# A change to a kernel

A Trainium2 kernel in raw Bass. Each change is traced through the code before it is run; then its result is given, and at the end why.

## The inputs

From the reference program:

~~~python
D_MODEL = 1024
BATCH = 1
SEQ = 512
DEPTH = 2
HEAD_DIM = 64
N_TOK_HEADS = 12
TOK_W = N_TOK_HEADS * HEAD_DIM
N_MEM_HEADS = 4
MEM_W = N_MEM_HEADS * HEAD_DIM
MIX_W = TOK_W + MEM_W
N_MEM = 256
Q_BLOCK = 128
DECAY_LORA = 64
AAA_LORA = 64
GATE_LORA = 128
RWKV_SHIFT_W = 3 * TOK_W + DECAY_LORA + AAA_LORA + GATE_LORA
RWKV_IN_W = RWKV_SHIFT_W + MEM_W
FOX_IN_W = 4 * TOK_W + N_TOK_HEADS + MEM_W
N_EXPERTS = 64
TOP_K = 6
D_EXPERT = 256
D_SHARED = 256
ROUTED_SCALE = 2.5
EXPERT_BLOCK = 128
N_FOX_LAYERS = (DEPTH + 1) // 2
N_RWKV_LAYERS = DEPTH // 2
DEEPNORM_ALPHA = (2 * DEPTH) ** 0.25
DEEPNORM_BETA = (8 * DEPTH) ** -0.25
LN_EPS = 1e-5
GN_EPS = 64e-5
kernel_name = 'hybrid_fox_rwkv7_memxattn_moe_deepnorm'
~~~

The reference program's inputs, by name, type and shape:

~~~text
x: float32 [1, 512, 1024]
mem: float32 [1, 256, 1024]
mem_ln_g: float32 [1024]
mem_ln_b: float32 [1024]
w_mem_kv: float32 [1024, 512]
fox_w_in: float32 [1, 1024, 3340]
fox_b_f: float32 [1, 12]
rwkv_w_in: float32 [1, 1024, 2816]
rwkv_mu: float32 [1, 2560]
rwkv_w0: float32 [1, 768]
rwkv_w2: float32 [1, 64, 768]
rwkv_a0: float32 [1, 768]
rwkv_a2: float32 [1, 64, 768]
rwkv_g2: float32 [1, 128, 768]
rwkv_k_k: float32 [1, 768]
rwkv_k_a: float32 [1, 768]
rwkv_r_k: float32 [1, 12, 64]
rwkv_lnx_g: float32 [1, 768]
rwkv_lnx_b: float32 [1, 768]
w_out: float32 [2, 1024, 1024]
ln1_g: float32 [2, 1024]
ln1_b: float32 [2, 1024]
w_router: float32 [2, 1024, 64]
router_bias: float32 [2, 64]
w_exp_gate: float32 [2, 64, 1024, 256]
w_exp_up: float32 [2, 64, 1024, 256]
w_exp_down: float32 [2, 64, 256, 1024]
w_sh_gate: float32 [2, 1024, 256]
w_sh_up: float32 [2, 1024, 256]
w_sh_down: float32 [2, 256, 1024]
ln2_g: float32 [2, 1024]
ln2_b: float32 [2, 1024]
~~~

## The kernel

This version passes the check below. Parts that the changes do not touch are left out, as marked.

~~~python
from contextlib import ExitStack
import numpy as np
import concourse.bass as bass
from concourse import mybir
F32, BF16, F16, I32, U32 = mybir.dt.float32, mybir.dt.bfloat16, mybir.dt.float16, mybir.dt.int32, mybir.dt.uint32
ALU, ACT, AX = mybir.AluOpType, mybir.ActivationFunctionType, mybir.AxisListType
P = 128
D = 1024
T = 512
NT = T // P
KD = D // P
DEPTH = 2
HD = 64
NH = 12
NMH = 4
TOKW = NH * HD
MEMW = NMH * HD
NMEM = 256
E = 64
TOPK = 6
FE = 256
SLOTS = 64
PAIRS = E // 2
LEVELS = T // SLOTS
EXTRA = LEVELS - 1
RUN = 8
MAX_PASSES = PAIRS + T * TOPK // SLOTS
NOBODY = 4096
PASS_STEPS = 2
WSLOTS = 3
# ... lines 31 to 37 stand in the diff
ALPHA = (2 * DEPTH) ** 0.25
# ... lines 39 to 45 stand in the diff
    pass
class Chain:
    def __init__(self, eng, sem, start=0):
        self.eng, self.sem, self.n = eng, sem, start
    def inc(self, ins):
        ins.then_inc(self.sem, 1)
        self.n = self.n + 1
        return ins
    def __call__(self, ins):
        self.inc(ins)
        self.eng.wait_ge(self.sem, self.n)
class Phase(ExitStack):
    def __init__(self, nc):
        super().__init__()
        self.nc, self.sems = nc, []
    def sem(self, name):
        self.sems.append(self.nc.alloc_semaphore(name=name))
        return self.sems[-1]
    def __exit__(self, *what):
        if what[0] is None:
            self.nc.clear_and_free_semaphores(self.sems)
            self.nc.all_engine_barrier()
        return super().__exit__(*what)
def wait_from(eng, sem, value):
    if not (isinstance(value, int) and value <= 0):
        eng.wait_ge(sem, value)
def constants(K, scope):
    nc = K.nc
    def sb(name, shape, dt=F32):
        return scope.enter_context(nc.sbuf_tensor(name, shape, dt))
    K.ident = sb("ident", [P, P])
    K.before = sb("before", [P, P], BF16)
    K.ident16 = sb("ident16", [P, P], BF16)
    K.causal = sb("causal", [P, P], BF16)
    K.upto = sb("upto_f32", [P, P])
    K.ones = sb("ones_f32", [P, P])
    K.heads = sb("heads", [P, P])
    K.masks4 = sb("masks4", [P, 4 * P], BF16)
    K.level = sb("level", [P, 7, P], BF16)
    K.blocks = sb("blocks", [P, P // BW, BW], BF16)
    K.ones16 = sb("ones16", [P, P], BF16)
    K.iota_e = sb("iota_e", [P, E])
    K.iota_s = sb("iota_s", [P, LEVELS, 2, SLOTS], F16)
    K.even = sb("even", [P, MAX_PASSES // 2])
    K.iota_j = sb("iota_j", [P, TOPK])
    K.levels = sb("levels", [P, EXTRA])
    K.rev_e = sb("rev_e", [P, E])
    K.rev_col = sb("rev_col", [P, 1])
    K.rank_at = sb("rank_at", [P, E])
    K.is_sorted = sb("is_sorted", [P, 1])
    K.fixed_rank = sb("fixed_rank", [P, 1])
    K.e_col16 = sb("e_col16", [P, 1], BF16)
    K.slot_cols = sb("slot_cols", [P, NT, PAIRS, 4], BF16)
    K.rank = sb("rank", [P, NT, E])
    K.gates = sb("gates", [P, NT, TOPK])
    K.plan_pair = sb("plan_pair", [1, MAX_PASSES + 4], I32)
    K.plan_level = sb("plan_level", [1, MAX_PASSES + 4], I32)
    K.plan_slot = sb("plan_slot", [1, MAX_PASSES + 4], I32)
    K.plan_turn = sb("plan_turn", [1, MAX_PASSES + 4], I32)
    K.plan_end = sb("plan_end", [1, PAIRS], I32)
    K.plan_turns = sb("plan_turns", [1, 1], I32)
    K.plan_expert = sb("plan_expert", [1, E], I32)
    scratch = sb("iota_scratch", [P, T // 2], I32)
    K.constants_made = scope.enter_context(nc.semaphore("constants_made"))
    ranked = K.rank_at[:, 4:E].rearrange("p (i j k) -> p i j k", i=ROUNDS, k=2)
    def make(pool):
        step = Chain(pool, K.constants_made)
        step.inc(pool.memset(K.ident[:], 0.0))
        step.inc(pool.memset(K.before[:], 1.0))
        step.inc(pool.memset(K.ones16[:], 1.0))
        step.inc(pool.memset(K.ident16[:], 0.0))
        step.inc(pool.memset(K.causal[:], 0.0))
        step.inc(pool.memset(K.upto[:], 1.0))
        step.inc(pool.memset(K.ones[:], 1.0))
        step.inc(pool.memset(K.rank[:], -1.0))
        step(pool.memset(K.slot_cols[:], 0.0))
        step.inc(pool.affine_select(out=K.ident[:], in_=K.ident[:], compare_op=ALU.not_equal, fill=1.0, base=0,
                                    pattern=[[-1, P]], channel_multiplier=1))
        K.ident_made = step.n
        step.inc(pool.affine_select(out=K.ident16[:], in_=K.ident16[:], compare_op=ALU.not_equal, fill=1.0, base=0,
                                    pattern=[[-1, P]], channel_multiplier=1))
        step.inc(pool.affine_select(out=K.causal[:], in_=K.causal[:], compare_op=ALU.is_ge, fill=-1e30, base=0,
                                    pattern=[[-1, P]], channel_multiplier=1))
        step.inc(pool.affine_select(out=K.upto[:], in_=K.upto[:], compare_op=ALU.is_ge, fill=0.0, base=0,
                                    pattern=[[1, P]], channel_multiplier=-1))
        step.inc(pool.affine_select(out=K.before[:], in_=K.before[:], compare_op=ALU.is_ge, fill=0.0, base=-1,
                                    pattern=[[1, P]], channel_multiplier=-1))
        for dst, pattern, base, mult in (
                *((K.iota_s[:, l:l + 4, a, :], [[SLOTS // 2, 8], [1 - 2 * a, RUN], [RUN, 4]], SLOTS * l + (RUN - 1) * a, 0)
                  for l in range(0, LEVELS, 4) for a in range(2)),
# ... lines 136 to 142 stand in the diff
            made = scratch[:, 0:n]
            step(pool.iota(made, pattern=pattern, base=base, channel_multiplier=mult))
            if len(dst.shape) == 3:
                made = made.rearrange("p (l s) -> p l s", l=dst.shape[1])
            elif len(dst.shape) == 4:
                made = made.rearrange("p (i j k) -> p i j k", i=dst.shape[1], k=dst.shape[3])
            step(pool.tensor_copy(dst, made))
        step(pool.tensor_scalar(K.fixed_rank[:], K.is_sorted[:], float(2 * E), None, ALU.add))
        step(pool.tensor_scalar(K.is_sorted[:], K.is_sorted[:], float(FIXED), None, ALU.is_ge))
        step(pool.tensor_scalar(K.rev_e[:, 0:1], K.is_sorted[:], -1.0, 1.0, ALU.mult, ALU.add))
        step(pool.tensor_tensor(K.fixed_rank[:], K.fixed_rank[:], K.rev_e[:, 0:1], ALU.mult))
        n = PAIRS
        step(pool.iota(scratch[:, 0:n], pattern=[[0, n]], base=0, channel_multiplier=1))
        step(pool.memset(K.level[:, 6, :], 1.0))
        for lv in range(5, -1, -1):
            nb, w = P // (2 << lv), 2 << lv
            same = K.level[:, lv, :].rearrange("p (b w) -> p b w", w=w)
            step(pool.memset(K.level[:, lv, :], 1.0))
            step(pool.affine_select(out=same, in_=same, compare_op=ALU.is_ge, fill=0.0, base=0, pattern=[[-w, nb], [0, w]], channel_multiplier=1))
            step(pool.affine_select(out=same, in_=same, compare_op=ALU.is_ge, fill=0.0, base=w - 1, pattern=[[w, nb], [0, w]], channel_multiplier=-1))
        step(pool.tensor_copy(K.heads[:], K.level[:, 5, :]))
        step(pool.tensor_copy(K.blocks[:].rearrange("p b k -> p (b k)"), K.level[:, BW.bit_length() - 2, :]))
        for lv in range(6, -1, -1):
            below = K.level[:, lv - 1, :] if lv else K.ident[:]
            step(pool.tensor_tensor(K.level[:, lv, :], K.level[:, lv, :], below, ALU.subtract))
            step(pool.tensor_tensor(K.level[:, lv, :], K.level[:, lv, :], K.upto[:], ALU.mult))
        for q in range(4):
            step(pool.tensor_copy(K.masks4[:, q * P:(q + 1) * P], (K.upto if q % 2 else K.before)[:]))
        for t in range(NT):
            step(pool.tensor_copy(K.slot_cols[:, t, :, 0], scratch[:, 0:n]))
            step(pool.memset(K.slot_cols[:, t, :, 1], float(P * t - NOBODY)))
        K.all_made = step.n
    return make
class FirstPass:
    def __init__(self, K, L, scope):
        def sb(name, shape, dt):
            return scope.enter_context(K.nc.sbuf_tensor(f"first_{name}{L}", shape, dt, side="right"))
        def sem(name):
            return scope.enter_context(K.nc.semaphore(f"first_{name}{L}"))
        self.K = K
# ... lines 183 to 189 left out
        K = self.K
# ... lines 191 to 210 left out
        K = self.K
# ... lines 212 to 218 left out
class SharedExpert:
    def __init__(self, K, L):
        self.room, self.gate_room = ExitStack(), ExitStack()
        scope = self.room
        self.hidden = scope.enter_context(K.nc.sbuf_tensor(f"sh_h{L}", [P, 2, T], F32, side="right"))
        self.src = K.in_["w_sh_down"][L].rearrange("(j p) d -> p j d", p=P)
        self.first = FirstPass(K, L, self.room)
# ... lines 226 to 235 left out
    def load_down(self, eng, room):
        self.w = room.rearrange("p (j d) -> p j d", j=2)
        eng.dma_start(self.w, self.src).then_inc(self.loaded, 16)
def routed_experts_tables(K, L, shared):
    nc, X, XT, ident = K.nc, K.X, K.XT, K.ident
    B = K.banks
    with Phase(nc) as scope:
        def sb(name, shape, dt=F32):
            return scope.enter_context(nc.sbuf_tensor(f"{name}{L}", shape, dt))
        def sem(name):
            return scope.sem(f"route{L}_{name}")
        w_up = sb("w_up", [P, KD * FE])
        negexp = sb("negexp", [P, NT, E])
        score = sb("score", [P, NT, E])
        choose = sb("choose", [P, NT, E])
        top = sb("top", [P, NT, 8])
        top_at = sb("top_at", [P, NT, 8], U32)
        top_f = sb("top_f", [P, NT, 8])
        hot = sb("hot", [P, NT * TOPK, E], BF16)
        hot_w = sb("hot_w", [P, NT * TOPK, E])
        mask = sb("mask", [P, NT, E])
        mask16 = sb("mask16", [P, NT, E], BF16)
        place16 = sb("place16", [P, NT, E], BF16)
        moved16 = sb("moved16", [P, NT, E], BF16)
        placeT = sb("placeT", [E, T], BF16)
        key_row = sb("key_row", [E, E])
        key_col = sb("key_col", [E, 1])
        beaten_by = sb("beaten_by", [E, 1])
        move16 = sb("move16", [E, E], BF16)
        gsum = sb("gsum", [P, NT, 1])
        most = sb("most", [P, PAIRS, 1])
        over = sb("over", [P, PAIRS, EXTRA])
        n_extra = sb("n_extra", [P, PAIRS])
        ended = sb("ended", [P, PAIRS - 1])
        plan = sb("plan", [P, 4])
        end = sb("end", [P, PAIRS])
        turn = sb("turn", [P, MAX_PASSES // 2])
        sh_e = sb("sh_e", [P, 2, T])
        sh_h = shared.hidden
        up_loaded = sem("up_loaded")
# ... lines 276 to 282 stand in the diff
        sh_gated, sh_hidden = sem("sh_gated"), sem("sh_hidden")
        steps = sem("steps")
        with nc.Block() as block:
            @block.sync
            def _(sp):
# ... lines 288 to 295 stand in the diff
                shared.first.gather(pool, L)
            @block.tensor
            def _(pe):
                def shared_products(gu, j, blocks=range(KD)):
                    weights = w_up if gu else shared.gate
                    if blocks[0] == 0 and gu:
                        pe.wait_ge(up_loaded, 16)
                    elif blocks[0] == 0:
                        pe.wait_ge(shared.gate_loaded, 16)
                    for k in blocks:
                        last = pe.matmul(B[gu * 2 + j][:], weights[:, k * FE + j * P:k * FE + (j + 1) * P],
                                         XT[:, k, :], start=(k == 0), stop=(k == KD - 1))
                    if blocks[-1] == KD - 1:
                        last.then_inc(sh_gu, 1)
                shared_products(0, 0)
                shared_products(0, 1, range(0, 4))
                pe.wait_ge(mask_done, 1)
                for t in range(NT):
                    pe.matmul(B[6][0:E, t * P:(t + 1) * P], place16[:, t, :], K.ident16[:], start=True, stop=True)
                for t in range(NT):
                    pe.matmul(B[7][0:E, 0:1], mask16[:, t, :], K.ones16[:, 0:1], start=(t == 0), stop=(t == NT - 1))
                for t in range(NT):
                    last = pe.matmul(B[7][:, E:2 * E], K.ones16[:], mask16[:, t, :], start=(t == 0), stop=(t == NT - 1))
                last.then_inc(counted, 1)
                shared_products(0, 1, range(4, 7))
                pe.wait_ge(move_made, 1)
                for t in range(NT):
                    pe.matmul(B[4][:, t * E:(t + 1) * E], placeT[:, t * P:(t + 1) * P], move16[:], start=True, stop=True)
                pe.matmul(B[7][0:1, 2 * E:3 * E], K.e_col16[0:E, :], move16[:], start=True, stop=True).then_inc(moved, 1)
                shared_products(0, 1, range(7, 8))
                pe.wait_ge(mask_moved, 1)
                for t in range(NT):
                    for t0 in range(t + 1):
                        last = pe.matmul(B[5][:, t * E:(t + 1) * E], (K.before if t0 == t else K.ones16)[:],
                                         moved16[:, t0, :], start=(t0 == 0), stop=(t0 == t))
                for t in range(NT):
                    last = pe.matmul(B[5][:, NT * E:(NT + 1) * E], K.ones16[:], moved16[:, t, :],
                                     start=(t == 0), stop=(t == NT - 1))
                last.then_inc(ranked, 1)
# ... lines 335 to 350 left out
            def _(dve):
# ... lines 352 to 354 left out
                step(dve.tensor_scalar_add(negexp[:], negexp[:], 1.0))
                step(dve.reciprocal(score[:], negexp[:]))
                step(dve.tensor_tensor(choose[:], score[:], shared.bias[:].to_broadcast([P, NT, E]), ALU.add))
                for t in range(NT):
                    step(dve.max(top[:, t, :], choose[:, t, :]))
                    last = dve.max_index(top_at[:, t, :], top[:, t, :], choose[:, t, :])
                    step.inc(last)
                dve.wait_ge(steps, step.n)
                step(dve.tensor_copy(top_f[:], top_at[:]))
                hot4 = hot[:].rearrange("p (t j) e -> p t j e", t=NT)
                hotw4 = hot_w[:].rearrange("p (t j) e -> p t j e", t=NT)
                for t in range(NT):
                    step.inc(dve.tensor_tensor(hot4[:, t], top_f[:, t, 0:TOPK].unsqueeze(2).to_broadcast([P, TOPK, E]),
                                               K.iota_e[:].unsqueeze(1).to_broadcast([P, TOPK, E]), ALU.is_equal))
                dve.wait_ge(steps, step.n)
                for t in range(NT):
                    step.inc(dve.tensor_tensor(hotw4[:, t], hot4[:, t], K.iota_j[:].unsqueeze(2).to_broadcast([P, TOPK, E]), ALU.mult))
                dve.wait_ge(steps, step.n)
                with nc.allow_low_precision(reason="whole numbers up to 6 are exact in bfloat16"):
                    step(dve.tensor_reduce(place16[:], hotw4.rearrange("p t j e -> p t e j"), AX.X, ALU.add))
                dve.tensor_scalar(mask16[:], place16[:], 0.0, None, ALU.is_gt).then_inc(mask_done, 1)
                dve.wait_ge(counted, 1)
                step.inc(dve.tensor_copy(placeT[:], B[6][0:E, :]))
                step.inc(dve.scalar_tensor_tensor(key_row[:, FIXED:E], B[7][0:E, E + FIXED:2 * E], float(E), K.rev_e[0:E, FIXED:E], ALU.mult, ALU.add))
                step(dve.scalar_tensor_tensor(key_col[:], B[7][0:E, 0:1], float(E), K.rev_col[0:E, :], ALU.mult, ALU.add))
                step(dve.tensor_scalar(key_row[:, FIXED:E], key_row[:, FIXED:E], key_col[:], None, ALU.is_gt))
                step(dve.tensor_reduce(beaten_by[:], key_row[:, FIXED:E], AX.X, ALU.add))
                step(dve.scalar_tensor_tensor(beaten_by[:], beaten_by[:], K.is_sorted[0:E, :], K.fixed_rank[0:E, :], ALU.mult, ALU.add))
                dve.tensor_scalar(move16[:], K.rank_at[0:E, :], beaten_by[:], None, ALU.is_equal).then_inc(move_made, 1)
                def shared_gate(j):
                    dve.wait_ge(sh_exp, j + 1)
                    dve.tensor_tensor(sh_e[:, j, :], sh_e[:, j, :], B[j][:], ALU.mult).then_inc(sh_gated, 1)
                def shared_hidden(j):
                    dve.wait_ge(sh_gated, j + 1)
                    dve.wait_ge(sh_gu, 3 + j)
                    dve.tensor_tensor(sh_h[:, j, :], sh_e[:, j, :], B[2 + j][:], ALU.mult).then_inc(sh_hidden, 1)
                dve.wait_ge(moved, 1)
# ... lines 392 to 398 stand in the diff
                for t in range(NT):
                    step.inc(dve.scalar_tensor_tensor(K.rank[:, t, 0:E], B[5][:, t * E:(t + 1) * E], 1.0, mask[:, t, :], ALU.add, ALU.mult))
                dve.wait_ge(steps, step.n)
                step(dve.tensor_scalar_add(K.rank[:, :, 0:E], K.rank[:, :, 0:E], -1.0))
                shared.first.one_hot(dve)
                cnt = B[5][:, NT * E:(NT + 1) * E].rearrange("p (i a) -> p i a", a=2)
                step(dve.tensor_reduce(most[:, :, 0], cnt, AX.X, ALU.max))
                step(dve.tensor_tensor(over[:], most[:].to_broadcast([P, PAIRS, EXTRA]), K.levels[:].unsqueeze(1).to_broadcast([P, PAIRS, EXTRA]), ALU.is_gt))
                step(dve.tensor_reduce(n_extra[:], over[:], AX.X, ALU.add))
                step(dve.tensor_scalar_add(n_extra[:], n_extra[:], 1.0))
                step(dve.tensor_tensor_scan(end[:], n_extra[:], n_extra[:], 0.0, ALU.add, ALU.bypass))
                shared.first.index_rows(dve)
                step(dve.tensor_scalar(turn[:], K.even[:], end[:, PAIRS - 1:PAIRS], None, ALU.is_lt))
                step(dve.tensor_reduce(gsum[:, 0, :], turn[:], AX.X, ALU.add))
                step.inc(dve.tensor_copy(K.plan_turns[:], gsum[0:1, 0, :]))
                step(dve.scalar_tensor_tensor(gsum[:, 1, :], gsum[:, 0, :], 2.0, end[:, PAIRS - 1:PAIRS], ALU.mult, ALU.subtract))
                step(dve.tensor_scalar(end[:, PAD_PAIR:PAIRS], end[:, PAD_PAIR:PAIRS], gsum[:, 1, :], None, ALU.add))
                step.inc(dve.tensor_copy(K.plan_end[:], end[0:1, :]))
                number = K.slot_cols[:, 0, 0, 0:1]
                step(dve.tensor_tensor(ended[:], end[:, 0:PAIRS - 1], number.to_broadcast([P, PAIRS - 1]), ALU.is_le))
                step(dve.tensor_reduce(plan[:, 0:1], ended[:], AX.X, ALU.add))
                step(dve.tensor_reduce(plan[:, 3:4], ended[:, WSLOTS - 1:PAIRS - 1:WSLOTS], AX.X, ALU.add))
                step(dve.scalar_tensor_tensor(plan[:, 1:2], plan[:, 3:4], -float(WSLOTS), plan[:, 0:1], ALU.mult, ALU.add))
                step(dve.tensor_tensor(ended[:], ended[:], end[:, 0:PAIRS - 1], ALU.mult))
                step(dve.tensor_reduce(plan[:, 2:3], ended[:], AX.X, ALU.max))
                step(dve.tensor_tensor(plan[:, 2:3], number, plan[:, 2:3], ALU.subtract))
                dve.tensor_scalar_min(plan[:, 2:3], plan[:, 2:3], float(EXTRA)).then_inc(planned, 1)
                for t in range(NT):
                    step.inc(dve.tensor_tensor(hotw4[:, t], hot4[:, t], score[:, t, :].unsqueeze(1).to_broadcast([P, TOPK, E]), ALU.mult))
                dve.wait_ge(plan_turned, 1)
                for q, table in enumerate((K.plan_pair, K.plan_slot, K.plan_level, K.plan_turn)):
                    step.inc(dve.tensor_copy(table[:], B[4][0:1, q * P:q * P + MAX_PASSES + 4]))
                dve.wait_ge(steps, step.n)
                step(dve.tensor_reduce(K.gates[:], hotw4, AX.X, ALU.add))
                step(dve.tensor_reduce(gsum[:, :, 0], K.gates[:], AX.X, ALU.add))
                step(dve.reciprocal(gsum[:], gsum[:]))
                step(dve.tensor_scalar_mul(gsum[:], gsum[:], ROUTED_SCALE))
# ... lines 436 to 440 left out
def load_expert(K, sp, L, e, slot, a, m, third=None):
    name = ("w_exp_gate", "w_exp_up", "w_exp_down")[m]
    src = K.in_[name].rearrange("l e r c -> (l e) r c")[bass.ds(L * E + e, 1)]
    src = src.rearrange("e (p k) f -> p (e k f)", p=P)
    sp.dma_start(third[m][a] if slot == 2 else K.W[:, slot, a, m, :], src).then_inc((K.w_gate, K.w_up, K.w_dn)[m][slot], 16)
def expert_loop(K, L, shared, out=None, next_weights=None):
    nc, B, ident = K.nc, K.banks, K.ident
    with Phase(nc) as scope:
        def sb(name, shape, dt=F32):
            return scope.enter_context(nc.sbuf_tensor(f"{name}{L}", shape, dt))
        def sem(name):
            return scope.sem(f"experts{L}_{name}")
# ... lines 453 to 465 left out
        third = [[K.room[:, 0, :], K.room[:, 1, :]], [high[:, 0, :], high[:, 1, :]], [high[:, 2, :], high[:, 3, :]]]
# ... lines 467 to 478 left out
        def entry(eng, table, n, most):
            return eng.value_load(table[0:1, bass.ds(n, 1)] if not isinstance(n, int) else table[0:1, n:n + 1],
                                  min_val=0, max_val=most)
        def through(n, s):
            return 8 * (n - s) + 16
        def weights(w, a, m):
            return third[m][a] if w == 2 else K.W[:, w, a, m, :]
# ... lines 486 to 489 left out
        def loop(eng, body):
            for u in range(2):
                body(u, u)
            turns = eng.value_load(K.plan_turns[0:1, 0:1], min_val=PAIRS // 2, max_val=MAX_PASSES // 2)
# ... lines 494 to 582 left out
                last.then_inc(down_done, 1)
        def keep_y(eng, s, n, half):
            wait_from(eng, stored[s], through(n - 2, s))
            eng.wait_ge(down_done, 2 * n + 1 + half)
            dst = y[s][:, half * 512:half * 512 + 512]
            if half == 0:
                eng.activation(dst, B[5][:], ACT.Copy).then_inc(y_a, 1)
            else:
                eng.tensor_copy(dst, B[6][:]).then_inc(y_d, 1)
        def scatter(pool, s, n):
            value = held(pool, n + 1)
            pool.wait_ge(cleared, 1)
            pool.wait_ge(y_a, value)
            pool.wait_ge(y_d, value)
            pool.indirect_dma_start(out=K.y_rows, out_offset=bass.IndirectOffsetOnAxis(ap=row[s][:], axis=0),
                                    in_=y[s], in_offset=None,
                                    bounds_check=TOPK * T - 1, oob_is_err=False).then_inc(stored[s], 16)
        with nc.Block() as block:
            @block.sync
            def _(sp):
                def experts_of(i):
                    return [sp.value_load(K.plan_expert[0:1, bass.ds(2 * i + a, 1)] if not isinstance(i, int) else K.plan_expert[0:1, 2 * i + a:2 * i + a + 1],
                                          min_val=0, max_val=E - 1) for a in range(2)]
                def passes_through(i):
                    return sp.value_load(K.plan_end[0:1, bass.ds(i, 1)] if not isinstance(i, int) else K.plan_end[0:1, i:i + 1], min_val=1, max_val=MAX_PASSES)
                def refill(i, slot):
                    passes, experts = passes_through(i), experts_of(i + WSLOTS)
                    used, used2 = held(sp, passes), held(sp, passes * 2)
                    sp.wait_ge(gate_done, 1)
                    sp.wait_ge(gate_done, used)
                    for a in range(2):
                        load_expert(K, sp, L, experts[a], slot, a, 0, third)
                    sp.wait_ge(gate_up_done, 1)
                    sp.wait_ge(gate_up_done, used)
                    for a in range(2):
                        load_expert(K, sp, L, experts[a], slot, a, 1, third)
                    sp.wait_ge(down_done, 2)
# ... lines 620 to 628 stand in the diff
                        refill(turn * WSLOTS + u, u)
                for u in range(left):
                    refill(turns * WSLOTS + u, u)
                last_third = held(sp, passes_through(PAIRS - WSLOTS) * 2)
                sp.wait_ge(down_done, 2)
                sp.wait_ge(down_done, last_third)
                ending.load_early(sp)
                ending.load(sp)
            @block.gpsimd
            def _(pool):
                pool.memset(xg[1], 0.0).then_inc(cleared, 1)
                pool.wait_ge(cleared, 1)
                gather(pool, 1, 1)
                def one_pass(n, u):
                    read = held(pool, 2 * (n + 1))
                    pool.wait_ge(cleared, 1)
                    pool.wait_ge(x_turned, read)
                    gather(pool, u, n + 2)
                    scatter(pool, u, n)
                loop(pool, one_pass)
                turns = pool.value_load(K.plan_turns[0:1, 0:1], min_val=PAIRS // 2, max_val=MAX_PASSES // 2)
                all_stored, all_gathered = held(pool, turns * 16), held(pool, turns * 16 + 16)
                for s in range(2):
                    pool.wait_ge(cleared, 1)
                    pool.wait_ge(stored[s], all_stored)
                    pool.wait_ge(gathered[s], all_gathered)
                pool.memset(tok_f[0][:], 0.0).then_inc(ending.y_stored, 1)
            @block.tensor
            def _(pe):
                turn_x(pe, 0, 0)
                slot_rows(pe, 1, 1)
                def one_pass(n, u):
                    early = isinstance(n, int)
                    slot = None if early and n == 0 else entry(pe, K.plan_slot, n, WSLOTS - 1)
                    turn = 0 if early else entry(pe, K.plan_turn, n, PAIRS // WSLOTS)
                    def from_slot(w):
                        gate_up(pe, u, n, turn, w)
# ... lines 666 to 687 left out
                turns = pe.value_load(K.plan_turns[0:1, 0:1], min_val=PAIRS // 2, max_val=MAX_PASSES // 2)
# ... lines 689 to 724 left out
    shared.room.close()
class Combination:
    def __init__(self, K, L, scope, shared, out, next_weights, room):
        def sem(name):
            return scope.sem(f"combine{L}_{name}")
        self.K, self.shared, self.out, self.next_weights = K, shared, out, next_weights
        self.rows = K.arena.rearrange("p (t j d) -> p t j d", t=NT, j=TOPK)
        self.y = K.y_rows.rearrange("(j t p) d -> t p j d", j=TOPK, p=P)
        self.diagonal = room[:, 0, :].rearrange("p (t j q) -> p t j q", t=NT, j=BY_TENSOR)
        self.down_room = room[:, 3, :]
# ... lines 735 to 738 left out
        self.ln = LayerNorm(K, scope, f"ln2_{L}", K.in_["ln2_g"][L:L + 1, :], K.in_["ln2_b"][L:L + 1, :],
                            room[:, 1:3, :].rearrange("p a n -> p (a n)"))
# ... lines 741 to 746 left out
    def load(self, sp):
        K, ln = self.K, self.ln
        sp.wait_ge(self.y_stored, 1)
        for t in range(NT):
            sp.dma_start(self.rows[:, t, BY_VECTOR:TOPK], self.y[t][:, BY_VECTOR:TOPK]).then_inc(self.loaded_t[t], 16)
            sp.dma_start(self.rows[:, t, 0:BY_VECTOR], self.y[t][:, 0:BY_VECTOR]).then_inc(self.loaded_v[t], 16)
# ... lines 753 to 757 left out
    def products(self, pe):
        B, shared = self.K.banks, self.shared
# ... lines 760 to 771 left out
        for t in range(NT):
            pe.wait_ge(self.loaded_t[t], 16)
            for half in range(2):
                for j in range(BY_TENSOR):
                    last = pe.matmul(B[2 * t + half][:], self.diagonal[:, t, j, :],
                                     self.rows[:, t, BY_VECTOR + j, half * 512:(half + 1) * 512],
# ... lines 778 to 783 left out
    def sums(self, dve):
        K, X, B = self.K, self.K.X, self.K.banks
        step = Chain(dve, self.added)
        for t in range(NT):
            dve.tensor_scalar_mul(X[:, t, :], X[:, t, :], ALPHA).then_inc(self.scaled, 1)
        for t in range(NT):
            dve.wait_ge(self.loaded_v[t], 16)
            dve.wait_ge(self.scaled, t + 1)
            for j in range(BY_VECTOR):
                step(dve.scalar_tensor_tensor(X[:, t, :], self.rows[:, t, j, :], K.gates[:, t, j:j + 1], X[:, t, :],
                                              ALU.mult, ALU.add))
            for half in range(2):
                dve.wait_ge(self.summed, 2 * t + half + 1)
                x = X[:, t, half * 512:(half + 1) * 512]
                step.inc(dve.tensor_tensor(x, x, B[2 * t + half][:], ALU.add))
# ... lines 799 to 803 left out
        K = self.K
# ... lines 805 to 814 left out
class LayerNorm:
    def __init__(self, K, scope, name, g, b, room=None):
        nc = K.nc
        self.src = (g, b)
        if room is not None:
            self.g, self.b = room[:, 0:D], room[:, D:2 * D]
# ... lines 821 to 834 left out
    def normalize(self, dve, x, t):
        step = Chain(dve, self.steps, t * 3)
# ... lines 837 to 843 left out
        ins = dve.scalar_tensor_tensor(x, x, self.mv[:, 0:1], self.g[:], ALU.subtract, ALU.mult)
# ... lines 845 to 854 left out
        self.K, self.banks = K, banks
# ... lines 856 to 882 left out
    def __init__(self, K, scope, name, src, dst, n_tiles, n_blocks=KD, n_banks=4):
        self.n_banks = n_banks
        self.K, self.dst, self.n_tiles, self.n_blocks, self.src = K, dst, n_tiles, n_blocks, src
# ... lines 886 to 916 left out
def fox_layer(K, L, j, make_constants):
    nc, B, arena = K.nc, K.banks, K.arena
# ... lines 919 to 933 left out
    room = arena[:, at[0] - NT * D:at[0]]
    NM = NMEM // P
    M = room[:, 0:NM * D].rearrange("p (t d) -> p t d", t=NM)
    MT = room[:, NM * D:NM * D + KD * NMEM].rearrange("p (k t) -> p k t", k=KD)
    w_in = K.in_["fox_w_in"][j].rearrange("(p k) n -> p k n", k=KD)
    mem_room = ExitStack()
    K.k_memT = mem_room.enter_context(nc.sbuf_tensor("k_memT", [P, NMH // 2, NMEM], F32, side="right"))
    c_parts = mem_room.enter_context(nc.sbuf_tensor("c_parts", [P, NH // 2, T], BF16, side="right"))
    K.v_mem = mem_room.enter_context(nc.sbuf_tensor("v_mem", [P, NMEM // P, MEMW], F32, side="right"))
    with Phase(nc) as scope:
        def sb(name, shape, dt=F32):
            return scope.enter_context(nc.sbuf_tensor(name, shape, dt))
        def sem(name):
            return scope.sem(f"foxin_{name}")
        NB = 4
        wc = [K.room[:, s, :].rearrange("p (k n) -> p k n", k=KD) if s < 2 else sb(f"foxw{s}", [P, KD, WC])[:] for s in range(NB)]
        wf = sb("foxwf", [P, KD, NH])
        bf = sb("foxbf", [NH, 1])
        fl = room[0:NH, NM * D:NM * D + T]
# ... lines 953 to 1107 left out
    pairs = [("tok", i) for i in range(NH // 2)] + [("mem", i) for i in range(NMH // 2)]
    with ExitStack() as scope:
        w_out = OutWeights(K, scope, L)
        with Phase(nc) as att_scope:
            att = attention(K, L, att_scope, pairs, dict(qT=qT, kT=kT, v=v, sgT=sgT, qmT=qmT, probT=probT, prob=prob, bias=c_parts), w_out)
            with nc.Block() as block:
                @block.sync
                def _(sp):
                    att.sync(sp)
                @block.gpsimd
                def _(pool):
                    att.gpsimd(pool)
                @block.tensor
                def _(pe):
                    att.tensor(pe)
                @block.scalar
                def _(act):
                    att.scalar(act)
                @block.vector
                def _(dve):
                    att.vector(dve)
        mem_room.close()
        shared = SharedExpert(K, L)
        output_projection(K, L, w_out, shared)
    return shared
class BlockSolver:
    def __init__(self, K, sems, name, heads):
        self.K, self.heads, self.name = K, heads, name
        self.rows = (heads.stop - heads.start) * NT * BLOCKS
        self.stored, self.loaded, self.steps, self.right_steps, self.solved = (
            sems.sem(f"solver_{x}{name}") for x in ("stored", "loaded", "steps", "right_steps", "solved"))
        self.parts = 1
    def take_room(self, scope, n_room=None):
        def sb(n, size):
            return scope.enter_context(self.K.nc.sbuf_tensor(f"solver_{n}{self.name}", [P, size], F32, side="right"))
        size = BW * BW
# ... lines 1144 to 1150 stand in the diff
            sp.dma_start(self.K.blocks_in[self.heads, :, b].rearrange("h c r k -> r (h c) k"),
                         self.diag[BW * b:BW * b + BW, self.heads].rearrange("p h c k -> p (h c) k")).then_inc(self.stored, 16)
    def load(self, sp):
        sp.wait_ge(self.stored, 16 * BLOCKS)
        sp.dma_start(self.n, self.K.blocks_in[self.heads].rearrange("h c b r k -> (h c b) r k")).then_inc(self.loaded, 16)
    def store(self, sp):
        sp.wait_ge(self.solved, self.parts)
        for i, h in enumerate(range(self.heads.start, self.heads.stop)):
            sp.dma_start(self.K.blocks_out[:, :, :, h, :].rearrange("c b r k -> (c b) r k"),
                         self.w[i * NT * BLOCKS:(i + 1) * NT * BLOCKS]).then_inc(self.K.solved_stored, 16)
    def solve(self, eng):
        return self.solve_columns(eng, self.steps, self.term, 0, BW)
    def solve_left(self, eng):
        return self.solve_columns(eng, self.steps, self.term, 0, RIGHT_AT)
    def solve_right(self, eng):
        return self.solve_columns(eng, self.right_steps, self.right_term, RIGHT_AT, BW)
    def solve_columns(self, eng, steps, term_room, first, end):
        step = Chain(eng, steps)
        n, w = self.n, self.w
        step(eng.memset(w[:, :, first:end], 0.0))
        step(eng.memset(self.w_flat[:, first * (BW + 1):(end - 1) * (BW + 1) + 1:BW + 1], 1.0))
        eng.wait_ge(self.loaded, 16)
        for t in range(end - 1, 0, -1):
            at = max(t, first)
            shape = [self.rows, t, end - at]
            term = term_room[:, 0:t * (end - at)].rearrange("q (r k) -> q r k", r=t)
            step(eng.tensor_tensor(term, n[:, 0:t, t:t + 1].to_broadcast(shape), w[:, t:t + 1, at:end].to_broadcast(shape), ALU.mult))
            last = eng.tensor_tensor(w[:, 0:t, at:end], w[:, 0:t, at:end], term, ALU.add)
            if t > 1:
                step(last)
            else:
                last.then_inc(self.solved, 1)
            yield
class Bases:
    def __init__(self, K, R, sems):
        self.K, self.R = K, R
# ... lines 1187 to 1204 left out
def attention(K, L, scope, pairs, d, w_out, solvers=None, bases=None, first_chunk=None):
    nc, B = K.nc, K.banks
    def sb(nm, shape, dt=F32):
        return scope.enter_context(nc.sbuf_tensor(f"att{L}_{nm}", shape, dt))
    def sem(nm):
        return scope.sem(f"att{L}_{nm}")
# ... lines 1211 to 1221 left out
        sem(n) for n in ("scored", "maxed", "exped", "inverted", "normed", "turned", "kept", "weighed", "out"))
# ... lines 1223 to 1251 left out
    def tensor(pe):
        def scores(n):
# ... lines 1254 to 1259 left out
            if kind == "tok":
                for rows, bank in halves:
                    pe.matmul(bank[:, 0:w], d["qT"][rows, i, t * P:(t + 1) * P], d["kT"][rows, i, 0:w],
                              start=True, stop=False, skip_group_check=True)
                for rows, bank in halves:
                    pe.matmul(bank[:, 0:w], K.ones16[rows, :], d["bias"][rows, i, 0:w], start=False, stop=False, skip_group_check=True)
                for rows, bank in halves:
                    pe.matmul(bank[:, t * P:(t + 1) * P], K.ident16[:], K.causal[:], start=False, stop=True, skip_group_check=True).then_inc(scored, 1)
            else:
                for rows, bank in halves:
                    pe.matmul(bank[:, 0:w], d["qmT"][rows, i, t * P:(t + 1) * P], K.k_memT[rows, i, :], start=True, stop=True).then_inc(scored, 1)
# ... lines 1271 to 1333 left out
        step = Chain(dve, steps)
# ... lines 1335 to 1388 left out
class LateOutWeights:
# ... lines 1390 to 1393 left out
        self.K = K
# ... lines 1395 to 1397 left out
    def load_two(self, eng, k):
        room, at = (self.last_two, k - 6) if k >= 6 else (self.first_six, k)
        eng.dma_start(room[:, at:at + 2, :], self.src[:, k:k + 2, :]).then_inc(self.loaded[k], 16)
    def part(self, k, n):
        room, at = (self.last_two, k - 6) if k >= 6 else (self.first_six, k)
        return room[:, at, n * 512:(n + 1) * 512]
# ... lines 1404 to 1408 left out
def output_projection(K, L, w_out, shared, tiles_ready=0):
    nc, B, X = K.nc, K.banks, K.X
    with Phase(nc) as scope:
# ... lines 1412 to 1419 left out
        with nc.Block() as block:
            @block.sync
            def _(sp):
# ... lines 1423 to 1425 left out
                for slot, a, m in free:
                    load_expert(K, sp, L, 2 * slot + a, slot, a, m)
                if later:
                    sp.wait_ge(made, 2 * (NT - tiles_ready))
                for slot, a, m in later:
                    load_expert(K, sp, L, 2 * slot + a, slot, a, m)
# ... lines 1432 to 1498 left out
    nc, B, arena = K.nc, K.banks, K.arena
# ... lines 1500 to 1555 left out
class RwkvWeights:
    def __init__(self, K, scope, R, j):
# ... lines 1558 to 1561 left out
        self.I, self.R, self.j = K.in_, R, j
        self.src = K.in_["rwkv_w_in"][j].rearrange("(p k) n -> p k n", k=KD)
        self.tiles = [carve(P, KD * P).rearrange("p (k n) -> p k n", k=KD) for s in range(WBUFS)]
        R.w2a2, R.lo, self.rows = carve(P, TOKW), carve(P, T), carve(N_VEC, P)
# ... lines 1566 to 1571 left out
    def begin(self, sp):
        I, j = self.I, self.j
# ... lines 1574 to 1579 left out
        for src, o in vectors:
            sp.dma_start(self.rows[o:o + src.shape[0], :], src).then_inc(self.small, 16)
        sp.dma_start(self.R.w2a2[0:64, :], I["rwkv_w2"][j]).then_inc(self.small, 16)
        sp.dma_start(self.R.w2a2[64:128, :], I["rwkv_a2"][j]).then_inc(self.small, 16)
def rwkv_inputs(K, R, j, weights, qmT, solvers, sems):
    nc, B = K.nc, K.banks
    with ExitStack() as scope:
        def sb(name, shape, dt=F32):
            return scope.enter_context(nc.sbuf_tensor(f"rin_{name}", shape, dt))
        def sem(name):
            return sems.sem(f"rin_{name}")
# ... lines 1591 to 1626 left out
        with nc.Block() as block:
# ... lines 1628 to 1640 left out
            def _(pe):
# ... lines 1642 to 1689 left out
                pe.transpose(B[0][:, 0:N_VEC], weights.rows, K.ident[0:N_VEC, 0:N_VEC]).then_inc(vec_t, 1)
# ... lines 1691 to 1733 left out
            def _(act):
                def keep_diagonal(i):
                    act.wait_ge(diag_made, i + 1)
                    for e in range(2):
                        for b in range(BLOCKS):
                            rows = slice(BW * b, BW * b + BW)
                            last = act.activation(diag[rows, 2 * i + e], diag_bank(i, e)[rows].rearrange("p (c t) -> p c t", c=NT)[:, :, rows], ACT.Copy)
# ... lines 1741 to 1790 left out
            def _(dve):
# ... lines 1792 to 1804 left out
                def sums(i):
# ... lines 1806 to 1809 left out
                    for c in range(NT):
                        w = ew[s][:, c * P:(c + 1) * P]
                        step.inc(dve.tensor_tensor_scan(Sx[s][:, c, 1:P + 1], w, w, 0.0, ALU.add, ALU.bypass))
                    dve.wait_ge(steps, step.n)
                    middle, end = Sx[s][:, :, P // 2], Sx[s][:, :, P]
                    step.inc(dve.tensor_scalar_mul(mid[s][:, 0, :], middle, C0))
                    step.inc(dve.tensor_scalar_mul(mid[s][:, 1, :], middle, -C0))
# ... lines 1817 to 1856 left out
def rwkv_chunks(K, R, j, bases, solvers, attend, w_out):
    nc, B = K.nc, K.banks
    with Phase(nc) as scope:
        def sb(name, shape, dt=F32):
            return scope.enter_context(nc.sbuf_tensor(f"rck_{name}", shape, dt))
        def sem(name):
            return scope.sem(f"rck_{name}")
# ... lines 1864 to 1985 left out
        room = [0]
        def carve(shape):
            n = int(np.prod(shape))
            room[0] += n
            return K.room_flat[:, room[0] - n:room[0]].rearrange("p (a b) -> p a b", a=shape[0])
# ... lines 1991 to 1993 left out
        dev, sq = (solvers[s].w_room[:, 0:TILES * P] for s in range(2))
        S = [solvers[s].w_room[:, TILES * P:TILES * (P + HD)].rearrange("p (i d) -> p i d", i=TILES) for s in range(2)]
# ... lines 1996 to 2359 left out
def shared_state(nc, scope, ins):
    def sb(name, shape, dt=F32):
        return scope.enter_context(nc.sbuf_tensor(name, shape, dt))
    def sem(name):
        return scope.enter_context(nc.semaphore(name))
    K = Names()
    K.nc, K.in_ = nc, ins
    K.banks = [scope.enter_context(nc.psum_tensor(f"bank{i}", [P, 512], F32)) for i in range(8)]
    K.X = sb("X", [P, NT, D])
    K.XT = sb("XT", [P, KD, T])
    K.Xk = K.X[:].rearrange("p t (q k) -> p t k q", k=KD)
    K.W = sb("W", [P, 2, 2, 3, KD * FE])
    K.arena = K.W[:].rearrange("p a b c d -> p (a b c d)")
    K.room = sb("room", [P, 2, KD * FE])
    K.room_flat = K.room[:].rearrange("p a n -> p (a n)")
    K.k_kept = nc.dram_tensor("k_kept", [P, NMH // 2, NMEM], F32).ap()
    K.v_kept = nc.dram_tensor("v_kept", [P, NMEM // P, MEMW], F32).ap()
    K.mem_stored, K.mem_back = sem("mem_stored"), sem("mem_back")
    K.x_rows = nc.dram_tensor("x_rows", [T, D], F32).ap()
    K.y_rows = nc.dram_tensor("y_rows", [TOPK * T, D], F32).ap()
    K.blocks_in = nc.dram_tensor("blocks_in", [NH, NT, BLOCKS, BW, BW], F32).ap()
    K.blocks_out = nc.dram_tensor("blocks_out", [NT, BLOCKS, BW, NH, BW], F32).ap()
    K.solved_stored = sem("solved_stored")
    K.w_gate = [sem(f"w_gate{s}") for s in range(WSLOTS)]
    K.w_up = [sem(f"w_up{s}") for s in range(WSLOTS)]
    K.w_dn = [sem(f"w_dn{s}") for s in range(WSLOTS)]
    K.x_stored, K.out_stored = sem("x_stored"), sem("out_stored")
    return K
def decoder_trunk(nc, ins, out):
    with ExitStack() as scope:
        K = shared_state(nc, scope, ins)
        make_constants = constants(K, scope)
        for L in range(DEPTH):
# ... lines 2393 to 2396 left out
            K.w_base = [L * 32 * len(range(s, PAIRS, WSLOTS)) for s in range(WSLOTS)]
# ... lines 2398 to 2419 left out
~~~

## The check

Each version is built for the chip and then run in the instruction-level simulator with its race detector on. The run must end, and the outputs must be finite and agree with the reference within bounds. A version can fail by a data race, a semaphore race, a deadlock, NaN or inf, wrong values, a read of memory that it has not written, or a refusal by the build. The simulator fills memory that was never written with NaN and refuses most reads of bytes that still belong to an earlier tile. The race detector takes semaphore waits and drains, with what follows from them, as order. Queue order serves between TensorE's matmuls and transposes, except in the row-tile case below; on another engine it does not order a compute instruction's write after an earlier compute instruction's read, whatever the distance. It also counts as data races, when nothing orders them, two engines on one PSUM bank and 32-partition quadrant, reads included; two matmuls from different row tiles of one tiling mode into one bank and quadrant; and two Pool instructions in which different Q7 cores both read or both write the same 16 partitions, the cores being counted from each operand's start partition. A wait on an engine's compute instruction covers its earlier compute instructions. Most reads of SBUF or PSUM bytes last written under another tensor's name are refused, padding included.

## Change 1, to the kernel above

~~~diff
--- before.py
+++ after.py
@@ -31,7 +31,7 @@
 PAD_PAIR = PAIRS // 2
 BY_VECTOR = 2
 BY_TENSOR = TOPK - BY_VECTOR
-FIXED = 2 * WSLOTS
+FIXED = 4
 ROUNDS = 5
 HALF = (PAIRS - 2) // ROUNDS // 2
 ROUTED_SCALE = 2.5
@@ -39,7 +39,7 @@
 LN_EPS = 1e-5
 BW = 32
 BLOCKS = P // BW
-RIGHT_AT = 24
+RIGHT_AT = 28
 RIGHT_TERM = 128
 GN_EPS = 64e-5
 class Names:
@@ -136,7 +136,7 @@
                 (K.even[:], [[2, MAX_PASSES // 2]], 0, 0), (K.iota_e[:], [[1, E]], 0, 0), (K.iota_j[:], [[1, TOPK]], 1, 0),
                 (K.levels[:], [[SLOTS, EXTRA]], SLOTS, 0), (K.rev_e[:], [[-1, E]], E - 1, 0), (K.rev_col[:], [[0, 1]], E - 1, -1),
                 (K.e_col16[:], [[0, 1]], 0, 1), (K.is_sorted[:], [[0, 1]], 0, 1),
-                *((ranked[:, :, HALF * h:HALF * h + HALF, :], [[2, ROUNDS], [2 * ROUNDS, HALF], [1, 2]], 2 * (ROUNDS * HALF - 1) * (1 - h), 0)
+                *((ranked[:, :, HALF * h:HALF * h + HALF, :], [[2, ROUNDS], [2 * ROUNDS, HALF], [1, 2]], 2 * ROUNDS * HALF * (1 - h), 0)
                   for h in range(2)),
                 (K.rank_at[:, 0:FIXED], [[1, FIXED]], 2 * E, 0)):
             n = int(np.prod(dst.shape[1:]))
@@ -276,7 +276,7 @@
         negexp_done = sem("negexp")
         mask_done = sem("mask")
         counted, move_made, moved, mask_moved = sem("counted"), sem("move_made"), sem("moved"), sem("mask_moved")
-        ranked = sem("ranked")
+        ranked, experts_ranked = sem("ranked"), sem("experts_ranked")
         sh_gu = sem("sh_gu")
         planned, plan_turned = sem("planned"), sem("plan_turned")
         sh_exp = sem("sh_exp")
@@ -288,8 +288,10 @@
                 sp.dma_start(w_up[:], K.in_["w_sh_up"][L].rearrange("(p k) f -> p (k f)", k=KD)).then_inc(up_loaded, 16)
                 for slot, a, m in LAST_PLACES:
                     load_expert(K, sp, L, 2 * slot + a, slot, a, m)
+                sp.wait_ge(experts_ranked, 1)
                 for a in range(2):
-                    load_expert(K, sp, L, 4 + a, 2, a, 0, [[K.room[:, 0, :], K.room[:, 1, :]]])
+                    e = sp.value_load(K.plan_expert[0:1, FIXED + a:FIXED + a + 1], min_val=0, max_val=E - 1)
+                    load_expert(K, sp, L, e, 2, a, 0, [[K.room[:, 0, :], K.room[:, 1, :]]])
                 sp.wait_ge(K.x_stored, 16 * NT * (L + 1))
             @block.gpsimd
             def _(pool):
@@ -392,7 +394,7 @@
                 at = B[4][:, 0:NT * E].rearrange("p (t e) -> p t e", t=NT)
                 step(dve.tensor_scalar(mask[:], at, 0.0, None, ALU.is_gt))
                 dve.tensor_copy(moved16[:], mask[:]).then_inc(mask_moved, 1)
-                step.inc(dve.tensor_copy(K.plan_expert[:], B[7][0:1, 2 * E:3 * E]))
+                dve.tensor_copy(K.plan_expert[:], B[7][0:1, 2 * E:3 * E]).then_inc(experts_ranked, 1)
                 with nc.allow_low_precision(reason="multiples of 512 up to 2560 are exact in bfloat16"):
                     step.inc(dve.tensor_scalar(K.slot_cols[:, :, :, 2:4], at.rearrange("p t (i a) -> p t i a", a=2), float(T), -float(T), ALU.mult, ALU.add))
                 dve.wait_ge(ranked, 1)
@@ -620,9 +622,10 @@
                     sp.wait_ge(down_done, used2)
                     for a in range(2):
                         load_expert(K, sp, L, experts[a], slot, a, 2, third)
+                third_pair = experts_of(WSLOTS - 1)
                 for m in range(1, 3):
                     for a in range(2):
-                        load_expert(K, sp, L, 4 + a, 2, a, m, third)
+                        load_expert(K, sp, L, third_pair[a], 2, a, m, third)
                 turns, left = divmod(PAIRS - WSLOTS, WSLOTS)
                 with sp.Fori(0, turns) as turn:
                     for u in range(WSLOTS):
@@ -1144,7 +1147,7 @@
         self.n_room = sb("n", size)[:] if n_room is None else n_room
         self.w_room = sb("w", size + size // 4 + RIGHT_TERM)[:]
         self.w_flat, self.term = self.w_room[0:self.rows, 0:size], self.w_room[0:self.rows, size:size + size // 4]
-        self.right_term = self.w_room[0:self.rows, size + size // 4 - RIGHT_TERM // 2:size + size // 4 + RIGHT_TERM]
+        self.right_term = self.w_room[0:self.rows, size + size // 4:size + size // 4 + RIGHT_TERM]
         self.n, self.w = (x.rearrange("q (r k) -> q r k", r=BW) for x in (self.n_room[0:self.rows], self.w_flat))
     def pass_blocks(self, sp):
         for b in range(BLOCKS):
~~~

### Trace

1. The diff, in order.
- `FIXED` goes from 6 to 4. It reaches `rank_at`, `is_sorted`, `fixed_rank` and the `key_row` columns.
- `RIGHT_AT` goes from 24 to 28, which moves the column split of `BlockSolver`.
- The iota base for `ranked` at h=0 goes from 2*(15-1)=28 to 2*5*3=30.
- New semaphore `experts_ranked`.
- In the routing phase SP waits for it, loads `plan_expert[4]` and `[5]`, then issues the gate DMAs into `K.room`.
- DVE's `plan_expert` copy increments `experts_ranked` instead of `steps`.
- In `expert_loop`, `third_pair = experts_of(2)` replaces experts 4 and 5 for m=1,2.
- `right_term` starts at `size + size // 4` and is 128 wide instead of 192.

2. Does `rank_at` still name each rank once? HALF = 30//5//2 = 3, and `ranked` covers columns 4..63 as 5x6x2 = 60. At h=1 the values are 2i+10j+k with base 0, which gives 0..29 once each. At h=0 they are 30..59. Columns 0..3 get 128..131 from `[[1, FIXED]], 2 * E`. Previously columns 4 and 5 (values 28, 29) were overwritten, leaving 58 ranks for 58 sorted experts. Now 60 ranks meet 60 sorted experts. All 64 columns are written, and the scratch use of 30 and 4 elements fits 256.

3. The expert side. `fixed_rank` becomes p+128, and `is_sorted` becomes p>=4. The factor in `rev_e[:, 0:1]` is 1-is_sorted, so partitions 0..3 hold 128..131 and the rest hold 0. Column 0 of `rev_e` is spoiled, but the reader starts at column 4: `K.rev_e[0:E, FIXED:E]`. The key is count*64+(63-e), distinct per expert, so `beaten_by` runs over 0..59 for e>=4. For e<4 it is multiplied by zero and gains 128+e. Hence `move16` is a permutation that keeps 0..3 in place.

4. Are `key_row` columns 4..63 all written before use? The write takes `B[7][0:E, E + FIXED:2 * E]`, columns 68..127. The matmul into `B[7][:, E:2 * E]` wrote 64..127 on all partitions, and `counted` covers it. Both later readers use `FIXED:E`. No unwritten element is read.

5. Which weights now belong to pairs 0, 1 and 2? Positions 0..3 are experts 0..3, so the early loads `2 * slot + a` for slots 0 and 1 stay right. `K.W` has only those two slots, and a slot-2 load needs `third`. Positions 4 and 5 now hold sorted experts. The gate load takes `plan_expert[FIXED + a]`, and FIXED = 4 = 2*2. The up and down loads take `experts_of(WSLOTS - 1)`, entries 4 and 5. All three matrices agree; refills begin at pair 3 through `experts_of(i + WSLOTS)`.

6. Is SP's read of `plan_expert` ordered after the write? DVE: `dve.tensor_copy(K.plan_expert[:], B[7][0:1, 2 * E:3 * E]).then_inc(experts_ranked, 1)`. The increment sits on the producing instruction, and SP waits for 1 before `value_load`. The values come from a bf16 product with numbers up to 63, exact, in an I32 table. Layer 1's rewrite follows layer 0's readers through `all_engine_barrier` in `Phase.__exit__`. The `expert_loop` reads come after the same exit.

7. Can SP's new wait close a cycle? The chain to `experts_ranked` is `mask_done` (after `negexp`), `counted`, `move_made`, `moved`. PE needs `up_loaded`, issued by SP before the wait, and `gate_loaded`, whose load is in lines left out but not in this SP block. What follows the wait on SP is the pair-2 gate load and its own wait on `x_stored`; neither feeds the printed DVE chain. PE's `moved` needs only `move_made`. No cycle appears.

8. What did the removed `steps` increment protect? `Chain.inc` raised both the semaphore and `n`, and both are now one lower, so the waits still match. No DVE instruction reads `plan_expert`. Could PE overwrite bank 7 while DVE reads it? None of the printed PE products after `moved` touches bank 7. Lines 335 to 350 are left out, but later DVE increments such as `planned` cover the copy, as a wait covers earlier instructions of that engine. The semaphore is made by `scope.sem`, so it is cleared at phase end for each layer, after SP has left the block.

9. Does moving the gate DMA disturb `K.room`? It is issued later within the same block, into the same two rows, and still adds 16 twice to `w_gate[2]`. The old version issued it early in that block, so the room was already free; no printed routing instruction uses it. The DMA form with a register expert is the one `refill` uses.

10. Solver, right part: columns 28..31, term size t*(32-max(t,28)). t=31 gives 31, t=30 gives 60, t=29 gives 87, t=28 gives 112, t=27 gives 108, t=1 gives 4. The maximum of 112 fits 128. The old split needed 24*8 = 192, exactly its old room.

11. Left part: `end` = 28, t from 27 down, size t*(28-t). t=27 gives 27, t=14 gives 196, t=1 gives 27. It occupies 1024..1219 of `w_room`. The right term starts at 1280 and ends by 1392 of 1408. Do the two overlap if run on different engines? No: 1220 <= 1280. With the old start of 1216, 1220 would have crossed by 4 elements, and the last hunk removes that. The full `solve` needs 16*16 = 256, also within `term`.

12. Result columns: left clears `w[:, :, 0:28]` and diagonals 0..891 step 33; right clears 28..31 and diagonals 924..1023. Each element is set once. Each t updates columns `at:end` only, from row t of the same columns, so the halves stay independent. `n` is only read. Later users of `w_room` sit behind the solve as before; the new right term lies higher than the old one.

13. The left generator now yields 27 times instead of 23, the right still 31. The code that draws from them is left out (inside `attention` and the RWKV lines), so whether it draws them to the end is not visible. `solved` comes at t=1, and `store` waits for `parts`. No printed line fixes the count at 23.

14. Small growth: one semaphore and two loaded values in each of two SP blocks. The register and semaphore totals cannot be formed. SBUF does not grow, as `sb("w", ...)` keeps its size.

15. Weighing: no fault was met. The riskiest new access is SP's read of `plan_expert[4:6]` in the routing phase, closed by `sp.wait_ge(experts_ranked, 1)`. Next is the enlarged left term, closed by the new `right_term` start. What remains uncertain is the unseen driver of the solver generators. The forecast is that the version passes.

Verdict before the run: it passes the check (chance of passing: 87 in 100).

### Result

The version passed the check. It also gave the right result on a Trainium2 chip.

## Why change 1 passed

A near version failed with a data race:

~~~text
RaceCondition: Single-core race (core 0)
WRITE(solver_w1) without proper synchronization with prior op READ(solver_w1) which is Pool instruction #285, but this WRITE is only synchronized with Pool instructions through #255.
Prior Instruction I-6677 :  PL TensorTensor wait:S[solver_right_steps1]>=3 out=[dt.float32@solver_w1_set+31:[[1408, 128], [32, 31]]] in=[dt.float32@solver_w1_set+31:[[1408, 128], [32, 31]], dt.float32@solver_w1_set+1216:[[1408, 128], [1, 31]]] op=AluOpType.add  update:S[solver_right_steps1]++1
[cut]
~~~

From that version to this one (the hunks that bear on the fault; 6 others are left out):

~~~diff
--- before.py
+++ after.py
@@ -1145,5 +1148,5 @@
         self.w_room = sb("w", size + size // 4 + RIGHT_TERM)[:]
         self.w_flat, self.term = self.w_room[0:self.rows, 0:size], self.w_room[0:self.rows, size:size + size // 4]
-        self.right_term = self.w_room[0:self.rows, size + size // 4 - RIGHT_TERM // 2:size + size // 4 + RIGHT_TERM]
+        self.right_term = self.w_room[0:self.rows, size + size // 4:size + size // 4 + RIGHT_TERM]
         self.n, self.w = (x.rearrange("q (r k) -> q r k", r=BW) for x in (self.n_room[0:self.rows], self.w_flat))
     def pass_blocks(self, sp):
~~~

The easiest place to break was the scratch of the split solver. With `RIGHT_AT = 28` the left part needs t*(28-t) elements of `term`: 195 at t=15, 196 at t=14, 195 at t=13. `w_room` keeps `w_flat` in 0..1023, so t=14 reaches element 1219. The line `self.right_term = self.w_room[0:self.rows, size + size // 4:size + size // 4 + RIGHT_TERM]` starts the right term at 1280; its largest use is 28*4 = 112, ending at 1391 of 1408.

The near version already had 28 but kept `- RIGHT_TERM // 2`, a start of 1216. The message's prior read is the Pool add at t=31 of the right part: `solver_w1_set+1216:[[1408, 128], [1, 31]]`. The write is unnamed; it is likely the left part's product at t=15, 14 or 13 on another engine, the only left steps that exceed 192 elements and enter 1216..1219. Nothing orders it after that read. At the old split of 24, the left part peaked at 12*12 = 144, ending at 1167, so the shared base was harmless.

The rule comes from the check: accesses by two engines to the same bytes, at least one of them a write, need an order from semaphore waits and drains, with what follows from them. The expert hunks are sound separately: ranks 0..59 meet 60 sorted experts, and `sp.wait_ge(experts_ranked, 1)` orders the new table read.

The trace in hindsight. The forecast was right. Step 11 decided it: left term 1024..1219, right term from 1280, and a crossing of 4 elements with the old start of 1216, which is the address in the message. Step 13 rested on the left-out code that draws from the generators, and step 11 left open which engines run the two parts. The pass settles that the 27 left yields are handled and that the register and semaphore totals of step 14 fit; the near run shows that the right part runs on Pool, and that some access not ordered with it writes the shared bytes. Steps 7 to 9 leaned partly on left-out lines for `gate_loaded`, bank 7 and the state of `K.room`; the run raised nothing there.

To carry over. When a split point between two concurrently solved column ranges moves, recompute the peak scratch of both sides over every loop trip, here t*(end-at), and compare each end with the other's start address.
